# A change to a kernel

A Trainium2 kernel in Tile. Each change is traced through the code before it is run; then its result is given, and at the end why.

## The inputs

From the reference program:

~~~python
D_MODEL = 1024
BATCH = 1
SEQ = 256
DEPTH = 2
GRID_W = 64
CTX_LEN = 256
BLOCK_Q = 128
RET_CHUNK = 128
ROPE_THETA = 10000.0
EPS = 1e-6
RET_HEADS = 8
RET_HEAD_DIM = 64
GQA_HEADS = 8
GQA_KV_HEADS = 2
GQA_HEAD_DIM = 64
GQA_GROUP = GQA_HEADS // GQA_KV_HEADS
MLA_HEADS = 8
MLA_Q_RANK = 384
MLA_KV_RANK = 256
MLA_NOPE = 64
MLA_ROPE = 32
MLA_V = 64
FFN_DIM = 2816
N_EXPERTS = 8
TOP_K = 2
EXPERT_DIM = 3584
RET_W = RET_HEADS * RET_HEAD_DIM
GQA_QW = GQA_HEADS * GQA_HEAD_DIM
GQA_KW = GQA_KV_HEADS * GQA_HEAD_DIM
L0_WIDTHS = (RET_W, RET_W, RET_W, RET_W, GQA_QW, GQA_KW, GQA_KW)
L0_IN = sum(L0_WIDTHS)
L0_SPLITS = tuple(int(v) for v in np.cumsum(L0_WIDTHS)[:-1])
L1_WIDTHS = (MLA_Q_RANK, MLA_KV_RANK, MLA_ROPE)
L1_IN = sum(L1_WIDTHS)
L1_SPLITS = tuple(int(v) for v in np.cumsum(L1_WIDTHS)[:-1])
kernel_name = "hybrid_retention_gqa_mla_moe_dit"
~~~

The reference program's inputs, by name, type and shape:

~~~text
x: float32 [1, 256, 1024]
c: float32 [1, 1024]
ctx: float32 [1, 256, 1024]
c_ctx: float32 [1024]
l0_ada_w: float32 [1024, 6144]
l0_ada_b: float32 [6144]
l0_norm1_g: float32 [1024]
l0_norm2_g: float32 [1024]
l0_w_in: float32 [1024, 2816]
l0_ret_log_decay: float32 [2, 8]
l0_q_norm_g: float32 [64]
l0_k_norm_g: float32 [64]
l0_w_out: float32 [1024, 1024]
l0_ffn_w1: float32 [1024, 2816]
l0_ffn_w3: float32 [1024, 2816]
l0_ffn_w2: float32 [2816, 1024]
l1_ada_w: float32 [1024, 6144]
l1_ada_b: float32 [6144]
l1_norm1_g: float32 [1024]
l1_norm2_g: float32 [1024]
l1_w_in: float32 [1024, 672]
l1_q_lora_g: float32 [384]
l1_kv_lora_g: float32 [256]
l1_w_uq: float32 [384, 768]
l1_w_ukv: float32 [256, 1024]
l1_q_nope_g: float32 [64]
l1_q_rope_g: float32 [32]
l1_k_nope_g: float32 [64]
l1_k_rope_g: float32 [32]
l1_w_out: float32 [512, 1024]
l1_router: float32 [1024, 8]
l1_exp_w1: float32 [8, 1024, 3584]
l1_exp_w3: float32 [8, 1024, 3584]
l1_exp_w2: float32 [8, 3584, 1024]
~~~

## The kernel

This version passes the check below. Parts that the changes do not touch are left out, as marked.

~~~python
from contextlib import ExitStack
import concourse.bass as bass
import concourse.tile as tile
from concourse import mybir
from concourse.masks import make_identity
from concourse._compat import with_exitstack
F32 = mybir.dt.float32
F32R = mybir.dt.float32r
I32 = mybir.dt.int32
AF = mybir.ActivationFunctionType
ALU = mybir.AluOpType
AX = mybir.AxisListType
PSUM = bass.MemoryType.PSUM
P = 128
D = 1024
KD = D // P
# ... lines 17 to 40 left out
def hybrid_kernel(ctx: ExitStack, tc: tile.TileContext, i, out):
    nc = tc.nc
    ACT, DVE, PE = nc.scalar, nc.vector, nc.tensor
    const = ctx.enter_context(tc.tile_pool(name="const", bufs=1))
    res = ctx.enter_context(tc.tile_pool(name="res", bufs=1))
    small = ctx.enter_context(tc.tile_pool(name="small", bufs=2))
    modp = ctx.enter_context(tc.tile_pool(name="modp", bufs=1))
    units = ctx.enter_context(tc.tile_pool(name="units", bufs=2))
    psp = ctx.enter_context(tc.tile_pool(name="psp", bufs=1, space=PSUM))
    cnt = [0]
    def nm(s):
        cnt[0] += 1
        return f"{s}_{cnt[0]}"
    def psum(tag):
        return psp.tile([P, 512], F32, tag=tag, bufs=BANKS[tag], name=nm("ps"))
    def v3(ap, a):
        return ap.rearrange("p (a b) -> p a b", a=a)
    def mm(o, l, r, start, stop):
        PE.matmul(o, l, r, start=start, stop=stop)
    UR = (units, "uraw", 2)
    rings = {"raw": [UR] * 2, "H": [(units, "uH", 2)] * 2, "L": [(units, "uL", 2)] * 2}
# ... lines 62 to 65 left out
        return pool.tile([P, 2048], F32 if kind == "raw" else F32R, tag=tag, bufs=n, name=nm(tag))
    def load_unit(src, shape):
        n = shape[0] * shape[1]
        t = ring_tile("raw")
        nc.sync.dma_start(v3(t[:, :n], shape[0]), src)
        return t
    def split_to(H, L, src, inorder=False):
        h = ACT.copy(H, src)
        l = DVE.tensor_sub(L, src, H.bitcast(F32))
        if inorder:
            tc.keep_in_program_order(h)
            tc.keep_in_program_order(l)
    def split_unit(src, shape):
        n = shape[0] * shape[1]
        raw = load_unit(src, shape)
        H, L = ring_tile("H"), ring_tile("L")
# ... lines 82 to 85 left out
    def tok(t):
        return slice(t * P, (t + 1) * P)
# ... lines 88 to 94 left out
        ps = {t: psum(tag) for t, tag in zip(toks, tags)}
        for k0 in range(0, ktiles, kmax):
# ... lines 97 to 111 left out
        for _, f in rows_pieces(*args):
# ... lines 113 to 126 left out
        for _, _, f in sorted(todo, key=lambda x: x[:2]):
            f()
    def rstd(ms, n, scale=None):
# ... lines 130 to 137 left out
        DVE.tensor_scalar(ii, a.bitcast(I32), 1, None, op0=ALU.logical_shift_right)
        DVE.tensor_scalar(y.bitcast(I32), ii, -1.0, MAGIC, op0=ALU.mult, op1=ALU.add)
        DVE.tensor_scalar(a, a, -0.5, None, op0=ALU.mult)
        for _ in range(3):
# ... lines 142 to 175 left out
    class Ada:
# ... lines 177 to 186 left out
        def step(self, n=1):
            for _ in range(n):
                if self.k == KD:
                    return
                raw = self.load(self.k)
# ... lines 192 to 201 left out
        ps = psum("T")
# ... lines 203 to 220 left out
    def gate_rows(row, j0, s, pool, tag, bufs=1):
# ... lines 222 to 228 left out
    def add_gated(ps, g, xr, t, c0, cn, pool, tag="gtmp", bufs=2):
# ... lines 230 to 232 left out
    def norm_rows(xr, pool, junk=None, tag="xn", act=()):
        ms = small.tile([P, 2], F32, tag="ms", name=nm("ms"))
        xn = []
        if not junk:
            both = pool.tile([P, 2, D], F32, tag=tag, bufs=1, name=nm("xn"))
        for t in range(2):
            o = pool.tile([P, D], F32, tag=junk, bufs=1, name=nm("xn")) if junk else both[:, t, :]
            ACT.activation(o, xr[:, t, :], AF.Square, scale=1.0 / 32.0, accum_out=ms[:, t:t + 1])
            xn.append(xr[:, t, :] if junk else o)
        rs = rstd(ms, 2)
# ... lines 243 to 248 left out
    def mod_split(xn, s1, sh, s, pool, X, col0, hft="hf", kps=range(KD // 2)):
        for kp in kps:
# ... lines 251 to 254 left out
            hf = pool.tile([P, 2, 256], F32, tag=hft, bufs=2, name=nm("hf"))
            for kk in range(2):
# ... lines 257 to 262 left out
                else:
                    ACT.activation(hf[:, kk, :], src, AF.Identity, scale=s1[:, k, s:s + 1],
                                   bias=0.0 if sh is None else sh[:, k, s:s + 1])
            g, r = 2 * kp // X.per, 2 * kp % X.per
            split_to(X.hs[g][:, r:r + 2, col0:col0 + 256], X.ls[g][:, r:r + 2, col0:col0 + 256], hf)
    def softmax_rows(ps, nk, scale, pool, sums, col, bufs=3):
# ... lines 269 to 278 left out
    x_r = load_res("rx", i["x"])
# ... lines 280 to 300 left out
        ps = psum("T")
# ... lines 302 to 308 left out
    xp = ctx.enter_context(tc.tile_pool(name="xp", bufs=1))
    l0 = ctx.enter_context(ExitStack())
    la = l0.enter_context(tc.tile_pool(name="la", bufs=1))
    lt = l0.enter_context(tc.tile_pool(name="lt", bufs=2))
    X_TAGS = (("a0", "a2"), ("h0", "h1"))
    def x_tiles(n):
        return [xp.tile([P, 4, 512], F32R, tag=tg, name="x1" + tg) for tg in X_TAGS[n]]
    X = Split(*([t] for t in x_tiles(0)), 4)
    keep_rings = dict(rings)
    CB, H2, H3 = ((xp, t, 1) for t in ("xn", "h2", "h3"))
# ... lines 319 to 323 left out
        us = [ring_tile("raw") for _ in range(2)]
# ... lines 325 to 328 left out
        ps = psum(("ada", "o")[q % 2])
# ... lines 330 to 354 left out
        for kp in range(KD // 2):
# ... lines 356 to 373 left out
        hf = lt.tile([P, 512], F32, tag="hf", bufs=2, name=nm("hf"))
# ... lines 375 to 405 left out
    cb = xp.tile([P, 2048], F32, tag="xn", name="cb")
# ... lines 407 to 417 left out
    sg = res.tile([P, 4, 512], F32, tag="rc", name="sg")
    gq = {}
    ss = small.tile([P, 40], F32, tag="ss40", bufs=1, name="ss")
# ... lines 421 to 431 left out
    DVE.tensor_scalar(lg256, lgt, 256.0, None, op0=ALU.mult)
# ... lines 433 to 471 left out
    def gqa_scores(t, hp):
# ... lines 473 to 475 left out
        for hf in range(2):
# ... lines 477 to 481 left out
        rc = small.tile([P, 2], F32, tag="grc", bufs=3, name=nm("grc"))
# ... lines 483 to 495 left out
        for half in range(n // 2):
# ... lines 497 to 509 left out
            tmp = lt.tile([P, 512], F32, tag="hf", bufs=2, name=nm("osum"))
# ... lines 511 to 519 left out
    def rv_evac(u):
        def evac(t, ps):
# ... lines 522 to 526 left out
            vc = lt.tile([P, 4, 64], F32, tag="hf", bufs=2, name=nm("vc"))
            DVE.scalar_tensor_tensor(vc, mu.unsqueeze(2).to_broadcast([P, 4, 64]), -1.0 / 64.0, v, op0=ALU.mult, op1=ALU.add)
            hs = slice(4 * u, 4 * u + 4)
            for hf in range(2):
                h2 = slice(4 * u + hf, 4 * u + 4, 2)
                split_to(rv[t][:, h2, hf, :], rv[t][:, h2, 1 - hf, :], vc[:, hf::2, :])
        return evac
    def cols_chunks(w, c0, evacs):
        ws = []
        def chunk(b, n, st):
            if not ws:
                ws.extend(split_unit(w_src(w, 0, KD, c0, 256), (KD, 256)))
            if n == 0:
                st["ps"] = psum("mm")
            ps, (wh, wl) = st["ps"], ws
            if n < 2:
                for k in range(4 * n, 4 * n + 4):
                    mm(ps, wh[:, k, tok(b)], X.H(k, slice(0, 512)), k == 0, False)
                    mm(ps, wh[:, k, tok(b)], X.L(k, slice(0, 512)), False, False)
            else:
                for k in range(KD):
                    mm(ps, wl[:, k, tok(b)], X.H(k, slice(0, 512)), False, k == KD - 1)
                evacs[b](ps)
        out = []
        for b in range(2):
            st = {}
            out.append([(1, lambda b=b, n=n, st=st: chunk(b, n, st)) for n in range(3)])
# ... lines 554 to 570 left out
    for t in (2, 3, 0, 1):
        for hp in range(4):
            if (t, hp) == (3, 0):
                heads.append((0.1, lambda: gqa_pre(0)))
            heads.append((1 if t < 2 else 0.5, lambda t=t, hp=hp: gqa_scores(t, hp)))
            if heads[1:]:
                heads.append((2 if t < 2 else 1, gqa_attend))
# ... lines 578 to 585 left out
    for hf in range(2):
        nc.gpsimd.memset(ones2[64 * hf:64 * hf + 64, hf:hf + 1], 1.0)
    def ret_masks(hp):
        W = []
        for hf in range(2):
# ... lines 591 to 593 left out
            ACT.activation(wb[:, 0, :], band[:, 2, :], AF.Identity, scale=lgt[:, 8 + h:9 + h])
            DVE.scalar_tensor_tensor(wf[:, 0, :], band[:, 1, :], lgt[:, h:h + 1], wb[:, 0, :], op0=ALU.mult, op1=ALU.add)
            ACT.activation(wf[:, 0, :], wf[:, 0, :], AF.Exp)
            DVE.tensor_add(wf[:, 0, P:2 * P], wf[:, 0, P:2 * P], ident)
            ACT.activation(wf[:, 1, :], band[:, 0, :], AF.Exp, scale=lgt[:, h:h + 1], bias=lg256[:, h:h + 1])
            ACT.activation(wb[:, 1, :], band[:, 0, :], AF.Exp, scale=nlg[:, h:h + 1], bias=lg256[:, 8 + h:9 + h])
            DVE.tensor_add(wf[:, 1, :], wf[:, 1, :], wb[:, 1, :])
            W.append(wf)
        return W
    rs = {}
    PAIRS = {"xx": (0, 0, 0), "xc": (0, 1, 1), "cc": (1, 1, 0)}
    def ret_scores(hp, part):
        qs, ks, _ = PAIRS[part]
        sps = [psum("S"), psum("S")]
        for kt in range(2):
            for hf in range(2):
                pr = slice(64 * hf, 64 * hf + 64)
# ... lines 611 to 613 left out
        for hf in range(2):
            f = lt.tile([P, 512], F32, tag="hf", bufs=2, name=nm("stf"))
            for kt in range(2):
                c = slice(256 * kt, 256 * kt + 256)
                DVE.scalar_tensor_tensor(f[:, c], sps[hf][:, c], 0.125,
                                         rs["W", hp][hf][:, PAIRS[part][2], P * (1 - kt):P * (1 - kt) + 256],
                                         op0=ALU.mult, op1=ALU.mult)
            st = lt.tile([P, 2, 512], F32R, tag="pt", bufs=4, name=nm("st"))
            split_to(st[:, 0, :], st[:, 1, :], f)
            sts.append(st)
        rs[part] = sts
    def ret_out(hp, part):
        qs, ks, _ = PAIRS[part]
        if part == "xx":
            rs["o"] = [psum("o"), psum("T")]
        for hf in range(2):
            o = rs["o"][hf][:, 256 * qs:256 * qs + 256]
            for kt in range(2):
                v = rv[2 * ks + kt][:, 2 * hp + hf, :, :].rearrange("p a c -> p (a c)")
                for p in range(2):
                    mm(o, v, rs[part][hf][:, p, 256 * kt:256 * kt + 256], part != "xc" and kt == 0 and p == 0,
                       part != "xx" and kt == 1 and p == 1)
        if part == "cc":
            oT = rs["oT", hp] = lt.tile([P, 512], F32, tag="sq", bufs=2, name=nm("oT"))
            for hf in range(2):
                a, b = slice(64 * hf, 64 * hf + 64), slice(64 - 64 * hf, 128 - 64 * hf)
                ACT.copy(oT[a, :], rs["o"][hf][b, :])
                DVE.tensor_add(oT[a, :], rs["o"][hf][a, :], oT[a, :])
    def ret_norm(hp):
        sq = lt.tile([P, 512], F32, tag="hf", bufs=2, name=nm("osq"))
        ACT.activation(sq, rs["oT", hp], AF.Square, scale=0.125)
# ... lines 645 to 651 left out
        rs["gs"] = gs
    def ret_gate(hp):
        tp = psum("T")
        for t in TOK:
            transpose(tp[:, tok(t)], rs["gs"][:, t, :, :].rearrange("p h d -> p (h d)"))
        DVE.tensor_mul(sg[:, :, tok(hp)], v3(tp[:, :], 4), v3(rs["oT", hp][:, :], 4))
    wps, wun = {}, {}
    def wo_load(ch, g):
        raw = ring_tile("raw")
        r3 = v3(raw[:, :], 4)
# ... lines 662 to 667 left out
        H, L = ring_tile("H"), ring_tile("L")
        split_to(H, L, raw)
        wun[ch, g] = v3(H[:, :], 4), v3(L[:, :], 4)
    WO_TAGS = {(0, 0): "mm", (0, 1): "mm", (0, 2): "ada", (0, 3): "S", (1, 0): "o", (1, 1): "S", (1, 2): "mm", (1, 3): "mm"}
    def wo_mm(ch, g, t):
# ... lines 673 to 676 left out
        H, L = cg if g else cr
        ps, (wh, wl) = wps[ch, t], wun[ch, g]
# ... lines 679 to 683 left out
    def ret_steps(hp):
        steps = [lambda: ret_scores(hp, "xx")]
        if hp:
            steps.append(lambda: ret_norm(hp - 1))
        steps += [lambda: ret_scores(hp, "xc"), lambda: ret_out(hp, "xx")]
        if hp:
            steps.append(lambda: ret_gate(hp - 1))
        if hp < 3:
            steps.append(lambda: rs.update({("W", hp + 1): ret_masks(hp + 1)}))
        steps += [lambda: ret_scores(hp, "cc"), lambda: ret_out(hp, "xc"), lambda: ret_out(hp, "cc")]
        return [(1, f) for f in steps]
    rs["W", 0] = ret_masks(0)
    for _, f in proj[0]:
        f()
    ada2 = Ada(0, 2)
    for hp in range(3):
        if hp == 1:
            tc.keep_in_program_order(ACT.activation(sg, sg, AF.Silu))
# ... lines 702 to 705 left out
    x_r = load_res("rx", i["x"])
    cr = [xp.tile([P, 4, 512], F32R, tag=f"a{n}", name=f"cr{n}") for n in (0, 2)]
    def cr_split(hp):
        split_to(v3(cr[0][:, hp, :], 4), v3(cr[1][:, hp, :], 4), sg[:, :, tok(hp)])
# ... lines 710 to 718 left out
    c_r = load_res("rc", i["ctx"])
    def wo_end(ch, t):
        wo_mm(ch, 0, t)
        add_gated(wps[ch, t], g1x if t < 2 else g1c, x_r if t < 2 else c_r, t % 2, 512 * ch, 512, lt, "prob", 4)
# ... lines 723 to 729 left out
    sh2 = mod_shift(mT, 2, "sh2_0")
    mT = mod_T(row2)
    s2 = mod_scale(mT, 0, "l0_norm2_g", "s2_0")
    hT = [xp.tile([P, 4, 512], F32R, tag=f"h{n}", name=f"h2{n}") for n in range(4)]
    X2 = Split(hT[:2], hT[2:], 4)
    xn = norm_rows(x_r, xp)
    for t in (2, 3):
        wo_mm(1, 1, t)
    for t in (2, 3):
        mod_split(xn, s2, sh2, 0, lt, X2, 0, kps=(2 * t - 4, 2 * t - 3))
        wo_end(1, t)
    l0.close()
    xq = ctx.enter_context(tc.tile_pool(name="xq", bufs=1))
# ... lines 743 to 747 left out
    xn = norm_rows(c_r, xp, tag="a0")
    mod_split(xn, s2, sh2, 1, ft, X, 256)
# ... lines 750 to 752 left out
    ada = Ada(1, 0)
    XS, CS, ALL = slice(0, 256), slice(256, 512), slice(0, 512)
    A = None
    def ffn_act(p1, p3, b, cs):
# ... lines 757 to 760 left out
        split_to(A.H(b, cs), A.L(b, cs), a[:, :n])
    def ffn_pair(part, b0, cs):
        f0, nb, n = PARTS[part][0] + b0, min(2, PARTS[part][1] - b0), cs.stop - cs.start
        ws = [split_unit(w_src(i[w], 0, KD, f0 * P, nb * P), (KD, nb * P)) for w in ("l0_ffn_w1", "l0_ffn_w3")]
        for b in range(nb):
            pp = []
            for w in ws:
                ps = psum("mm")
                block_cols(ps[:, :n], *w, tok(b), X, cs)
                pp.append(ps)
            ffn_act(*pp, b0 + b, cs)
    def ffn_down(part, s):
        f0, nf = PARTS[part]
        for ch in range(2):
            for t, ps in rows_gemm(A, i["l0_ffn_w2"], nf, 512 * ch, 512, (2 * s, 2 * s + 1),
                                   ("S", "S") if ch == 0 else ("T", "T"), w0=f0).items():
                add_gated(ps, (g2x, g2c)[s], (x_r, c_r)[s], t % 2, 512 * ch, 512, ft)
    def new_A():
        aT = [xp.tile([P, 4, 512], F32R, tag=f"a{n}", name=nm(f"a{n}")) for n in range(4)]
        return Split(aT[:2], aT[2:], 4)
    for part in range(2):
        A = new_A()
        f0, nf = PARTS[part]
        for b0 in range(0, nf, 2):
# ... lines 785 to 796 left out
            ada.step()
        for ch in range(2):
            for t, ps in rows_gemm(A, i["l0_ffn_w2"], nf, 512 * ch, 512, TOK, ("S", "S", "T", "T"), w0=f0).items():
                add_gated(ps, g2x if t < 2 else g2c, x_r if t < 2 else c_r, t % 2, 512 * ch, 512, ft)
    row0 = ada.row()
# ... lines 802 to 804 left out
    def new_A1():
        t = [xp.tile([P, 8, 256], F32R, tag=f"a{n}", name=nm(f"a{n}")) for n in range(4)]
        return Split(t[0:1], t[1:2], 8), Split(t[2:3], t[3:4], 8, 256)
    Ax, Ac = new_A1()
    half = []
    def blk(n, s=1):
        b0, w = 2 * (n // 2), n % 2
        ws = split_unit(w_src(i[("l0_ffn_w1", "l0_ffn_w3")[w]], 0, KD, (PARTS[2][0] + b0) * P, 2 * P), (KD, 2 * P))
        ps = psum("mm")
        for b in range(2):
            block_cols(ps[:, 256 * b:256 * b + 256], *ws, tok(b), X, (XS, CS)[s])
        half.append(ps)
        if w:
            p1, p3 = half
            half.clear()
# ... lines 820 to 823 left out
            split_to(A.hs[0][:, b0:b0 + 2, :], A.ls[0][:, b0:b0 + 2, :], v3(a[:, :], 2))
# ... lines 825 to 832 left out
    h3x = [xq.tile([P, KD, 256], F32R, tag=f"xp{n}", name=f"h3x{n}") for n in range(2)]
# ... lines 834 to 844 left out
    mk = [xp.tile([96, 8, 256], F32, tag=f"a{2 * n}", name=f"mk{n}") if n == 0 else None for n in range(2)]
    mv = [xp.tile([P, 2, 2, 512], F32R, tag=f"a{2 * n + 1}", name=f"mv{n}") if n == 0 else None for n in range(2)]
    def lora_T(rows, n, gname, X):
        for b in range(n // P):
# ... lines 849 to 853 left out
            ACT.activation(f, tp[:, :256], AF.Identity, scale=vecT[:, g0:g0 + 1])
            split_to(X.H(b, slice(0, 256)), X.L(b, slice(0, 256)), f)
    def lora(ps, n):
        ms = small.tile([P, 2], F32, tag="ms", name=nm("lms"))
        rows = []
        for t in range(2):
            r = ft.tile([P, 384], F32, tag="lr", bufs=2, name=nm("lr"))
            ACT.activation(r[:, :n], ps[t][:, :n], AF.Square, accum_out=ms[:, t:t + 1])
            rows.append(r)
        rs = rstd(ms, 2, 1.0 / n)
        for t in range(2):
            ACT.activation(rows[t][:, :n], ps[t][:, :n], AF.Identity, scale=rs[:, t:t + 1])
# ... lines 866 to 879 left out
    def rope_keys(s):
# ... lines 881 to 885 left out
        rs = rstd(ms, 2, 1.0 / 32.0)
        DVE.tensor_mul(k, k, rs.unsqueeze(2).to_broadcast([P, 2, 32]))
# ... lines 888 to 894 left out
    def kv_mm(CK, s, tt, ws, tags):
        wh, wl = ws
        for ch in range(2):
            cs = slice(512 * ch, 512 * ch + 512)
# ... lines 899 to 901 left out
    def kv_rows(pp, s, tt, kr_, rs2=None):
# ... lines 903 to 905 left out
        for ch in range(2):
            ACT.activation(s3[:, 4 * ch:4 * ch + 4, :], v3(pp[ch][:, :], 4)[:, :, :64], AF.Square, scale=0.125)
        DVE.reduce_sum(kss, s3, axis=AX.X)
        rs = rstd(kss, 8, 1.0 if rs2 is None else rs2[1][:, tt:tt + 1])
        ACT.copy(kr_[:, :, 64:], krr[:, 2 * s + tt, :].unsqueeze(1).to_broadcast([P, 8, 32]))
        for ch in range(2):
            hs = slice(4 * ch, 4 * ch + 4)
            u, rb = v3(pp[ch][:, :], 4)[:, :, :64], rs[:, hs].unsqueeze(2).to_broadcast([P, 4, 64])
            if rs2 is None:
                DVE.tensor_mul(kr_[:, hs, :64], u, rb)
            else:
                DVE.scalar_tensor_tensor(kr_[:, hs, :64], u, rs2[0][:, tt:tt + 1], rb, op0=ALU.mult, op1=ALU.mult)
        for ch in range(2):
            u = v3(pp[ch][:, :], 4)[:, :, 64:]
            H, L = (v3(mv[s][:, p, tt, 256 * ch:256 * ch + 256], 4) for p in range(2))
            if rs2 is None:
                split_to(H, L, u)
            else:
                r = rs2[0][:, tt:tt + 1]
                ACT.activation(H, u, AF.Identity, scale=r)
                DVE.scalar_tensor_tensor(L, u, r, H.bitcast(F32), op0=ALU.mult, op1=ALU.subtract)
# ... lines 927 to 938 left out
    def q_rows(pp, t):
# ... lines 940 to 945 left out
        DVE.tensor_scalar(qss[:, :8], qss[:, :8], 0.5, None, op0=ALU.mult)
        rs = rstd(qss, 16, 1.0 / 32.0)
        qr_ = kr_tile()
        for ch in range(2):
            u = v3(pp[ch][:, :384], 4)
            hs = slice(4 * ch, 4 * ch + 4)
            DVE.tensor_mul(qr_[:, hs, :64], u[:, :, :64], rs[:, hs].unsqueeze(2).to_broadcast([P, 4, 64]))
            DVE.tensor_mul(qr_[:, hs, 64:], u[:, :, 64:],
                           rs[:, 8 + 4 * ch:12 + 4 * ch].unsqueeze(2).to_broadcast([P, 4, 32]))
# ... lines 955 to 964 left out
    def kr_tile(tag="gx", bufs=1):
        if tag == "xn":
            return v3(xp.tile([P, 2048], F32, tag=tag, name=nm("krx"))[:, :768], 8)
        return v3(fa.tile([P, D], F32, tag=tag, bufs=bufs, name=nm("krx"))[:, :768], 8)
    blk(0)
    blk(1)
    xn = norm_rows(x_r, xp)
    mod_split(xn, s1, sh1, 0, ft, X3, 0)
    shc = [small.tile([P, KD], F32R, tag=f"shc{n}", bufs=1, name=f"shc{n}") for n in range(2)]
    split_to(*shc, sh1[:, :, 1])
    SHC = SplitRow(*shc)
    blk(2)
    ps_k, ps_b = [psum("S") for _ in range(2)], psum("o")
    for k0 in (0, 4):
        ws = split_unit(w_src(w_in1, k0, 4, 384, 288), (4, 288))
        for t in range(2):
            unit_rows(ps_k[t][:, :288], X3, *ws, k0, 4, KD, tok(t))
        unit_rows(ps_b[:, :288], SHC, *ws, k0, 4, KD, tok(0))
# ... lines 983 to 988 left out
    ps_q = rows_gemm(X3, w_in1, KD, 0, 384, (0, 1), ("o", "ada"))
# ... lines 990 to 995 left out
    pk = kv_mm(CK, 0, 0, ws, ("S", "S"))
    lora_T(rows_q, 384, "l1_q_lora_g", CQ)
    k0 = kv_rows(pk, 0, 0, kr_tile())
    pk = kv_mm(CK, 0, 1, ws, ("o", "ada"))
    blk(5)
    k1 = kv_rows(pk, 0, 1, kr_tile("xn"))
    ws = [split_unit(w_src(i["l1_w_uq"], 0, 3, 384 * ch, 384), (3, 384)) for ch in range(2)]
    blk(6)
    kv_T(k0, 0, 0)
    q0 = q_rows(q_mm(0, ws, ("S", "S")), 0)
    blk(7)
    kv_T(k1, 0, 1)
    mqt = xp.tile([96, 2, 4, 256], F32, tag="xn", name="mq")
    mq = [mqt[:, n, :, :] for n in range(2)]
    pq = q_mm(1, ws, ("o", "ada"))
    f0, nf = PARTS[2]
    msc = small.tile([P, 2, 2], F32, tag="msc", bufs=1, name="msc")
    h3c = [xp.tile([P, KD, 256], F32R, tag=f"h{n}", name=f"h3c{n}") for n in range(2)]
    C3 = Split(h3c[:1], h3c[1:], KD)
    rings["raw"] = [UR] * 2 + [(xq, "xp0", 1), (xq, "xp1", 1), (xp, "h2", 1)]
    ada1 = Ada(1, 1)
    ada1.step(2)
    def c_half(ch, pss):
        for t, ps in pss.items():
            add_gated(ps, g2c, c_r, t % 2, 512 * ch, 512, ft)
        for t in range(2):
            o = ft.tile([P, 512], F32, tag="a", bufs=2, name=nm("csq"))
            ACT.activation(o, c_r[:, t, 512 * ch:512 * ch + 512], AF.Square, scale=1.0 / 32.0,
# ... lines 1024 to 1030 left out
    pc = rows_gemm(A, i["l0_ffn_w2"], nf, 512, 512, (2, 3), ("S", "S"), w0=f0)
# ... lines 1032 to 1035 left out
    ps_k = [psum("mm") for _ in range(2)]
# ... lines 1037 to 1045 left out
    rs = rstd(ms, 2)
    rows, ms = [], small.tile([P, 2], F32, tag="ms", name=nm("cms"))
    for t in range(2):
        r = ft.tile([P, 384], F32, tag="lr", bufs=2, name=nm("lr"))
        DVE.scalar_tensor_tensor(r[:, :256], ps_k[t][:, :256], rs[:, t:t + 1], cbias[:, :256], op0=ALU.mult, op1=ALU.add)
        rows.append(r)
# ... lines 1052 to 1054 left out
    for t in range(2):
        DVE.scalar_tensor_tensor(krr[:, 2 + t, :], ps_k[t][:, 256:288], rs[:, t:t + 1], cbias[:, 256:288],
                                 op0=ALU.mult, op1=ALU.add)
# ... lines 1058 to 1063 left out
    mk[1] = xp.tile([96, 8, 256], F32, tag="a2", name="mk1")
    mv[1] = xp.tile([P, 2, 2, 512], F32R, tag="a3", name="mv1")
# ... lines 1066 to 1068 left out
    pk = [kv_mm(CK, 1, tt, ws, (("S", "S"), ("mm", "mm"))[tt]) for tt in range(2)]
    ada1.step(2)
    kc = [kv_rows(pk[0], 1, 0, kr_tile(), (rs2, rs2q))]
    row1 = ada1.row()
    ada2 = Ada(1, 2, "o")
    ada2.step(2)
    kv_T(kc[0], 1, 0)
    kc.append(kv_rows(pk[1], 1, 1, kr_tile(), (rs2, rs2q)))
    ada2.step(2)
    kv_T(kc[1], 1, 1)
    fts.close()
# ... lines 1080 to 1087 stand in the diff
    mqueue = []
    def mla_scores(t, h):
        if h % 2 == 0:
            st["sum", t, h // 2] = small.tile([P, 2], F32, tag="msum", name=nm("msum"))
        ps = psum("S")
        for s in range(2):
            mm(ps[:, 256 * s:256 * s + 256], mq[h // 4][:, h % 4, tok(t)], mk[s][:, h, :], True, True)
        mqueue.append(softmax_rows(ps, 512, 96.0 ** -0.5, lt, st["sum", t, h // 2], h % 2, 4))
    def mla_attend(t, hp, between):
        pr = [mqueue.pop(0) for _ in range(2)]
        rc = small.tile([P, 2], F32, tag="mrc", name=nm("mrc"))
        DVE.reciprocal(rc, st["sum", t, hp])
        rw = lt.tile([P, 2, 64], F32, tag="rw", bufs=1, name=nm("rw"))
        DVE.tensor_copy(rw, rc.unsqueeze(2).to_broadcast([P, 2, 64]))
        pts = []
        for half in range(2):
            tp = psum("T")
            for j in range(2):
                for hf in range(2):
                    transpose(tp[:, tok(2 * j + hf)], pr[hf][:, tok(2 * half + j)])
            pt = lt.tile([P, 2, 512], F32R, tag="probT", bufs=2, name=nm("probT"))
            split_to(pt[:, 0, :], pt[:, 1, :], tp)
            pts.append(pt)
            if between:
                between.pop(0)()
        o_ps = psum("o")
        mm(o_ps[:, 256:384], rw.rearrange("p a b -> p (a b)"), ident, True, True)
        for kt in range(4):
            r = slice(256 * (kt % 2), 256 * (kt % 2) + 256)
# ... lines 1117 to 1124 left out
        for hf in range(2):
            r = slice(64 * hf, 64 * hf + 64)
            DVE.tensor_mul(ov[r, :], o_ps[r, tok(hf)], rb[r, :])
        split_to(o12[:, 0, hp, tok(t)], o12[:, 1, hp, tok(t)], ov)
    wo_raw = []
    def w_out_gated(c):
        raw = load_unit(w_src(i["l1_w_out"], 0, 4, 512 * c, 512), (4, 512))
        for k in range(4):
            nc.gpsimd.tensor_mul(raw[:, 512 * k:512 * k + 512], raw[:, 512 * k:512 * k + 512], g1x[:, 512 * c:512 * c + 512])
        wo_raw.append(raw)
    def out_proj(t, hp):
        if "w" not in st:
            st["w"] = []
            for raw in wo_raw:
                H, L = ring_tile("H"), ring_tile("L")
                split_to(H, L, raw)
                st["w"].append((v3(H[:, :], 4), v3(L[:, :], 4)))
        if hp == 0:
            st["ops"] = [psum("mm") for _ in range(2)]
        for ch in range(2):
            wh, wl = st["w"][ch]
            ps = st["ops"][ch]
# ... lines 1147 to 1163 left out
    ACT.activation(zero, ident, AF.Copy, scale=0.0)
    def route(t, also=lambda n: None):
        ms = small.tile([P, 2], F32, tag="ms2", name=nm("ms2"))
        for ch in range(2):
            cs = slice(512 * ch, 512 * ch + 512)
            DVE.tensor_add(x_r[:, t, cs], x_r[:, t, cs], st["ops"][ch])
            o = fa.tile([P, 512], F32, tag="ck", name=nm("xsq"))
            ACT.activation(o, x_r[:, t, cs], AF.Square, scale=1.0 / 32.0, accum_out=ms[:, ch:ch + 1])
        also(0)
        tT = fa.tile([P, KD, P], F32, tag="cq", name="tT")
        for ch in range(2):
            tp = psum("T")
            for k in range(4):
                transpose(tp[:, tok(k)], x_r[:, t, tok(4 * ch + k)])
            ACT.copy(tT[:, 4 * ch:4 * ch + 4, :], v3(tp[:, :], 4))
        also(1)
        if t == 0:
            st["rt"] = psum("ada")
        lps = st["rt"][:, NE * t:NE * t + NE]
        for k in range(KD):
# ... lines 1184 to 1190 stand in the diff
        eq = small.tile([P, NE, NE], F32, tag="req", bufs=1, name=nm("req"))
        lj = lg[:, t, :].unsqueeze(1).to_broadcast([P, NE, NE])
        le = lg[:, t, :].unsqueeze(2).to_broadcast([P, NE, NE])
        DVE.tensor_tensor(gt, lj, le, op=ALU.is_gt)
        DVE.tensor_tensor(eq, lj, le, op=ALU.is_equal)
        DVE.tensor_mul(eq, eq, tri)
        DVE.tensor_add(gt, gt, eq)
        DVE.reduce_sum(rank[:, t, :], gt, axis=AX.X)
        DVE.tensor_scalar(sel[:, t, :], rank[:, t, :], 1.5, None, op0=ALU.is_lt)
        st["rs", t] = rs
        pps = st["rt"][:, NE * (t + 2):NE * (t + 3)]
        tmp = const.tile([P, NE], F32, tag="rtmp", name=nm("rtmp"))
        DVE.tensor_scalar(tmp, sel[:, t, :], -4096.0, 4096.0, op0=ALU.mult, op1=ALU.add)
        also(3)
        for t_ in range(t + 1):
            mm(pps, trit[:, t - t_, :], sel[:, t_, :], t_ == 0, t_ == t)
# ... lines 1207 to 1214 stand in the diff
        if e:
            tc.keep_in_program_order(ins)
    def gather_mm(ps, S, kp, ts):
# ... lines 1218 to 1238 stand in the diff
    pairs = [(t, hp) for t in range(2) for hp in range(4)]
    ada2.step(2)
    for hf in range(2):
        mla_scores(0, hf)
    row2 = ada2.row()
    for n, (t, hp) in enumerate(pairs):
        nxt = [lambda q=q, hf=hf: mla_scores(q[0], 2 * q[1] + hf) for q in pairs[n + 1:n + 2] for hf in range(2)]
        mla_attend(t, hp, nxt)
        if n < 2:
            w_out_gated(n)
        if n == 1:
            s2 = mod_scale(mod_T(row2), 0, "l1_norm2_g", "s2_1")
            DVE.tensor_mul(routS, rout, s2[:, :, 0:1].to_broadcast([P, KD, NE]))
            lps = psum("ada")
            for k in range(KD):
                mm(lps[:, :NE], sh2[:, k, 0:1].to_broadcast([P, P]), rout[:, k, :], k == 0, k == KD - 1)
# ... lines 1255 to 1265 left out
    rings["raw"], ringpos["raw"] = [UR] * 2, 0
    first = [(load_unit(w_src(i["l1_exp_w1"][0], k0, 4, 0, 512), (4, 512)), ring_tile("H"), ring_tile("L")) for k0 in (0, 4)]
# ... lines 1268 to 1270 left out
    gathers = {1: [(0, "S")], 2: [(1, "S")], 3: [(2, "o"), (3, "mm")]}
    def fill(n):
        for kp, tag in gathers.get(n, ()):
            gather_first(kp, tag)
        for p, u, c in quarters.get(n, ()):
            raw, H, L = first[u]
            cs = slice(512 * c, 512 * c + 512)
            if p == "H":
                ins = ACT.copy(H[:, cs], raw[:, cs])
            else:
                ins = DVE.tensor_sub(L[:, cs], raw[:, cs], H[:, cs].bitcast(F32))
            tc.keep_in_program_order(ins)
    fill(-1)
    route(1, fill)
# ... lines 1285 to 1291 stand in the diff
    outv = rows_view(out)
    g2 = {}
    def weights():
        for m, r in ((m1, 0.0), (m2, 1.0)):
            tc.keep_in_program_order(DVE.tensor_scalar(m, rank, r, None, op0=ALU.is_equal))
        v1 = const.tile([P, 2], F32, tag="v1", name="v1")
        v2 = const.tile([P, 2], F32, tag="v2", name="v2")
        tmp = const.tile([P, 2, NE], F32, tag="rtmp", name="rtmp2")
        DVE.tensor_mul(tmp, m1, lg)
        DVE.reduce_sum(v1, tmp, axis=AX.X)
        DVE.tensor_mul(tmp, m2, lg)
        DVE.reduce_sum(v2, tmp, axis=AX.X)
# ... lines 1304 to 1307 left out
        DVE.tensor_scalar(wt1, e2, 1.0, None, op0=ALU.add)
# ... lines 1309 to 1314 left out
    def count():
        ps = psum("ada")
        for t in range(2):
            tc.keep_in_program_order(PE.matmul(ps[:, :NE], trit[:, 1, :], sel[:, t, :], start=t == 0, stop=t == 1))
        cmax = const.tile([P, 1], F32, tag="cmax", name="cmax")
        tc.keep_in_program_order(DVE.reduce_max(cmax, ps[:, :NE], axis=AX.X))
        DVE.tensor_copy(cmi, cmax)
    def moe(half):
        STs, xe, Ss = {}, {}, {}
        def gather_begin(e):
            if e == 0 and half == 0:
                Ss[e] = S0
            else:
                Ss[e] = modp.tile([P, 2, 2, P], F32R, tag="adab", name=nm("S"))
                for t in range(2):
                    select(Ss[e], half, e, t)
            for ee in range(2):
                xe[e + ee] = xp.tile([P, 2, KD, P], F32R, tag=("a1", "a3", "h3")[(e + ee) % 3], name=nm("xe"))
        def gather_S(e):
            tp = psum("T")
            for ee in range(2):
                for t in range(2):
                    transpose(tp[:, tok(2 * ee + t)], Ss[e][:, t, ee, :].bitcast(F32))
            for ee in range(2):
                s = mo.tile([P, 256], F32R, tag="ST", bufs=4, name=nm("ST"))
                ACT.copy(s, tp[:, 256 * ee:256 * ee + 256])
                STs[e + ee] = s
        def gather_step(e, kp, tag=None):
            if e == 0 and half == 0:
                ps = first_ps[kp]
                gather_mm(ps, Ss[e], kp, (1,))
            else:
                ps = psum(tag or ("ada", "o")[kp % 2])
                gather_mm(ps, Ss[e], kp, (0, 1))
            hf = hf_tile(kp, tag)
            for kk in range(2):
                k = 2 * kp + kk
                o = ps[:, 256 * kk:256 * kk + 256]
                if tag and kk:
                    DVE.tensor_scalar(hf[:, kk, :], o, s2[:, k, 0:1], sh2[:, k, 0:1], op0=ALU.mult, op1=ALU.add)
                else:
                    ACT.activation(hf[:, kk, :], o, AF.Identity, scale=s2[:, k, 0:1], bias=sh2[:, k, 0:1])
            def split(ee, pin=False):
                x_ = xe[e + ee]
                split_to(x_[:, 0, 2 * kp:2 * kp + 2, :], x_[:, 1, 2 * kp:2 * kp + 2, :], hf[:, :, tok(ee)], pin)
            split(0)
            if not tag:
                split(1)
            return split
        def hf_tile(kp, tag):
            if tag:
                if kp % 2 == 0:
                    spare.append(mo.tile([P, 2, 2, 256], F32, tag="aa", bufs=2, name=nm("mhf")))
                return spare[-1][:, kp % 2, :, :]
            return mo.tile([P, 2, 256], F32, tag="hf", name=nm("mhf"))
        spare, seconds = [], []
        def transposed(a):
            tp = psum("T")
            for b in range(4):
                transpose(tp[:, tok(b)], a[:, tok(b)])
            aa = mo.tile([P, 2, 4, P], F32R, tag="aa", bufs=2, name=nm("aa"))
            split_to(aa[:, 0, :, :], aa[:, 1, :, :], v3(tp[:, :], 4))
            return aa
        def second(e, j, aa, yps, then=None):
            for u in range(2):
                if u and then:
                    then()
                r0 = (4 * j + 2 * u) * P
                wh, wl = split_unit(i["l1_exp_w2"][e, r0:r0 + 2 * P, :].rearrange("(k p) c -> p k c", p=P), (2, D))
                for ch in range(2):
                    cs = slice(512 * ch, 512 * ch + 512)
                    for k in range(2):
                        b = 2 * u + k
                        mm(yps[ch], aa[:, 0, b, :], wh[:, k, cs], j == 0 and b == 0, False)
                        mm(yps[ch], aa[:, 1, b, :], wh[:, k, cs], False, False)
                for ch in range(2):
                    cs = slice(512 * ch, 512 * ch + 512)
                    for k in range(2):
                        b = 2 * u + k
                        mm(yps[ch], aa[:, 0, b, :], wl[:, k, cs], False, j == NJ - 1 and b == 3)
        def second_last(e, j, aa, yps):
            y = mo.tile([P, 2, D], F32R, tag="y", name=nm("y"))
            for ch in range(2):
                cs = slice(512 * ch, 512 * ch + 512)
                for b0, n in ((0, 4),) if ch == 0 else ((0, 2), (2, 2)):
                    wh, wl = split_unit(w_src(i["l1_exp_w2"][e], 4 * j + b0, n, 512 * ch, 512), (n, 512))
                    for b in range(n):
                        mm(yps[ch], aa[:, 0, b0 + b, :], wh[:, b, :], False, False)
                        mm(yps[ch], aa[:, 1, b0 + b, :], wh[:, b, :], False, False)
                    for b in range(n):
                        mm(yps[ch], aa[:, 0, b0 + b, :], wl[:, b, :], False, b0 + b == 3)
                y_parts(yps, (ch,), y)
                scatter(e, y, (("o", "ada"), ("mm", "mm"))[ch], (ch,))
                for t in range(2):
                    nc.sync.dma_start(outv[:, t, cs], x_r[:, t, cs])
        def y_parts(yps, chs=(0, 1), y=None):
            if y is None:
                y = mo.tile([P, 2, D], F32R, tag="y", name=nm("y"))
            for ch in chs:
                cs = slice(512 * ch, 512 * ch + 512)
                g = mo.tile([P, 512], F32, tag="hf", name=nm("yg"))
                DVE.tensor_mul(g, yps[ch], g2[ch])
                split_to(y[:, 0, cs], y[:, 1, cs], g)
            return y
        def scatter(e, y, tags=("o",), chs=(0, 1)):
            n = 0
            for t in range(2):
                for ch in chs:
                    cs = slice(512 * ch, 512 * ch + 512)
                    ps = psum(tags[n % len(tags)])
                    n += 1
                    l = STs[e][:, tok(t)]
                    mm(ps, l, y[:, 0, cs], True, False)
                    mm(ps, l, y[:, 1, cs], False, True)
                    DVE.scalar_tensor_tensor(x_r[:, t, cs], ps, gat[:, t, e:e + 1], x_r[:, t, cs],
# ... lines 1430 to 1436 stand in the diff
            if half == 0:
                fill(6 + kp)
        ready = [(v3(H[:, :], 4), v3(L[:, :], 4)) for _, H, L in first] if half == 0 else []
        pend, yst, yps = None, None, None
        for e in range(NE):
            for j in range(NJ):
                x_ = xe[e]
                XE = Split([x_[:, 0, :, :]], [x_[:, 1, :, :]], KD)
                pp = []
                for wi, w in enumerate((i["l1_exp_w1"], i["l1_exp_w3"])):
                    ps = psum("mm")
                    for k0 in (0, 4):
                        wh, wl = ready.pop(0) if ready else split_unit(w_src(w[e], k0, 4, 512 * j, 512), (4, 512))
                        unit_rows(ps, XE, wh, wl, k0, 4, KD, tok(0))
                        if seconds and wi == 1:
                            for _ in range(2):
                                seconds.pop(0)(1, True)
                        if wi == 0 and k0 == 0:
                            if pend is not None:
                                pend = (pend[0], pend[1], transposed(pend[2]), pend[3])
                            if yst is not None and j == 1:
                                scatter(*yst)
                                yst = None
                        if wi == 0 and k0 == 4 and e % 2 == 1 and e < NE - 1:
                            if j == 1:
                                gather_begin(e + 1)
                            if 2 <= j < 6:
                                gather_step(e + 1, j - 2)
                            if j == 6:
                                gather_S(e + 1)
                    pp.append(ps)
                a = mo.tile([P, 512], F32, tag="a", name=nm("ma"))
                tc.keep_in_program_order(ACT.activation(a, pp[0], AF.Silu))
                DVE.tensor_mul(a, a, pp[1])
                if e == 0 and j == 0:
                    gather_S(0)
                if half == 0 and e == 0 and j == 1:
                    weights()
                    count()
                    for ch in range(2):
# ... lines 1477 to 1481 left out
                if end:
                    aa = []
                    def then():
                        aa.append(transposed(a))
                if pend is not None:
# ... lines 1487 to 1489 left out
                if j == 0:
                    yps = [psum("S"), psum("S")]
                pend = (e, j, a, yps)
        second_last(pend[0], pend[1], aa[0], pend[3])
# ... lines 1494 to 1520 left out
def kernel(**inputs):
# ... lines 1522 to 1533 left out
    out = nc.dram_tensor("out_0_dram", (1, NT, D), F32, kind="ExternalOutput").ap()
# ... lines 1535 to 1538 left out
~~~

## The check

Each version is built for the chip and then run in the instruction-level simulator with its race detector on. The run must end, and the outputs must be finite and agree with the reference within bounds. A version can fail by a data race, a semaphore race, a deadlock, NaN or inf, wrong values, a read of memory that it has not written, or a refusal by the build. The simulator fills memory that was never written with NaN and refuses most reads of bytes that still belong to an earlier tile. Tile gives a tile its slot at its first write; tiles of one tag take their slots in the order in which the code first writes them, while other ready work may be reordered; a deadlock over slots is found when the kernel is built.

## Change 1, to the kernel above

~~~diff
--- before.py
+++ after.py
@@ -1080,8 +1080,7 @@
     lt = l1.enter_context(tc.tile_pool(name="l1t", bufs=2))
     o12 = xp.tile([P, 2, 4, 256], F32R, tag="h3", name="o12")
     O = Split([o12[:, 0, :, :]], [o12[:, 1, :, :]], 4)
-    xnL = res.tile([P, 2, D], F32R, tag="rc", name="xnL")
-    xnH = xq.tile([P, 2, D], F32R, tag="xp0", name="xnH")
+    xn2 = res.tile([P, 2, D], F32, tag="rc", name="xn2")
     routS = fa.tile([P, KD, NE], F32, tag="routS", name="routS")
     shR = fa.tile([P, NE], F32, tag="shR", name="shR")
     st = {}
@@ -1184,7 +1183,7 @@
             mm(lps, tT[:, k, :], routS[:, k, :], k == 0, k == KD - 1)
         DVE.tensor_add(ms[:, 0:1], ms[:, 0:1], ms[:, 1:2])
         rs = rstd(ms[:, 0:1], 1)
-        ACT.activation(xnH[:, t, :], x_r[:, t, :], AF.Identity, scale=rs)
+        ACT.activation(xn2[:, t, :], x_r[:, t, :], AF.Identity, scale=rs)
         also(2)
         DVE.scalar_tensor_tensor(lg[:, t, :], lps, rs, shR, op0=ALU.mult, op1=ALU.add)
         gt = small.tile([P, NE, NE], F32, tag="rgt", bufs=1, name=nm("rgt"))
@@ -1207,8 +1206,6 @@
         DVE.tensor_add(pos[:, t, :], tmp, pps)
         select(S0, 0, 0, t)
         also(4)
-        if t == 0:
-            xn_low(0)
     def select(S, half, e, t):
         ins = DVE.tensor_tensor(S[:, t, :, :], iota[:, half, :].unsqueeze(1).to_broadcast([P, 2, P]),
                                 pos[:, t, e:e + 2].unsqueeze(2).to_broadcast([P, 2, P]), op=ALU.is_equal)
@@ -1218,21 +1215,14 @@
         for kk in range(2):
             o = ps[:, 256 * kk:256 * kk + 256]
             for t in ts:
-                for x_ in (xnH, xnL):
-                    mm(o, x_[:, t, tok(2 * kp + kk)], S[:, t, :, :].rearrange("p a b -> p (a b)"),
-                       len(ts) == 2 and x_ is xnH and t == 0,
-                       x_ is xnL and t == 1 and (kk == 1 or len(ts) == 2))
+                mm(o, xn2[:, t, tok(2 * kp + kk)], S[:, t, :, :].rearrange("p a b -> p (a b)").bitcast(F32),
+                   len(ts) == 2 and t == 0, t == 1 and (kk == 1 or len(ts) == 2))
     first_ps = []
     def gather_first(kp, tag):
         ps = psum(tag)
         tc.keep_in_program_order(PE.matmul(ps, zero, zero[:, 0:1].to_broadcast([P, 512]), start=True, stop=False))
         gather_mm(ps, S0, kp, (0,))
         first_ps.append(ps)
-    def xn_low(t):
-        for c in range(0, D, 512):
-            cs = slice(c, c + 512)
-            tc.keep_in_program_order(DVE.scalar_tensor_tensor(
-                xnL[:, t, cs], x_r[:, t, cs], st["rs", t], xnH[:, t, cs].bitcast(F32), op0=ALU.mult, op1=ALU.subtract))
     g1x = gate_rows(row1, 0, 0, fa, "gc")
     sh2 = mod_shift(mod_T(row1), 2, "sh2_1")
     S0 = modp.tile([P, 2, 2, P], F32R, tag="adab", name="S0")
@@ -1285,7 +1275,7 @@
     table(AF.Silu)
     l1.close()
     mo = ctx.enter_context(tc.tile_pool(name="mo", bufs=1))
-    steady = [UR] * 2 + [(xq, "xp1", 1)] + [(xp, t, 1) for t in ("h0", "h1", "h2", "a0", "a2", "xn")] + [(mo, "raw", 2)] * 2
+    steady = [UR] * 2 + [(xq, "xp1", 1), (xq, "xp0", 1)] + [(xp, t, 1) for t in ("h0", "h1", "h2", "a0", "a2", "xn")] + [(mo, "raw", 2)] * 2
     H3, Y = (xp, "h3", 1), (mo, "y", 1)
     rings["raw"] = (steady + [H3, Y]) * 3 + steady + [H3] + steady * 80
     ringpos["raw"] = 2
@@ -1430,7 +1420,6 @@
                                              op0=ALU.mult, op1=ALU.add)
         gather_begin(0)
         if half == 0:
-            xn_low(1)
             fill(5)
         for kp in range(KD // 2):
             seconds.append(gather_step(0, kp, ("ada", "o", "S", "S")[kp]))
~~~

### Trace

1. The diff, hunk by hunk.
 - Hunk 1: `xnL` (pool res, tag "rc") and `xnH` (pool xq, tag "xp0") go. `xn2` [P, 2, 1024] F32 takes "rc", 8192 bytes per partition.
 - Hunk 2: the ACT write in `route` goes to `xn2`.
 - Hunk 3: `xn_low(0)` goes from the end of `route(0)`.
 - Hunk 4: `gather_mm` issues one matmul per (kk, t) instead of two, with `S` bitcast to F32. `xn_low` is deleted.
 - Hunk 5: `steady` gains `(xq, "xp0", 1)`. The raw ring sequence after it shifts.
 - Hunk 6: `xn_low(1)` goes from `moe`.

2. Is `xn2` large enough, and free when written? `xnL` was also [P, 2, D] at 4 bytes under "rc", so the size is equal. The earlier "rc" tile is `c_r`. The first write of the tag moves from `xn_low(0)` to the ACT in the middle of `route(0)`. The printed uses of `c_r` end in `c_half`, before `kv_rows` and the MLA pairs. Nothing in `route(0)` before the ACT reads `c_r`, so no slot cycle arises.

3. Are both halves of `xn2` written before they are read? `route(t)` writes `xn2[:, t, :]`. `gather_first` calls `gather_mm(..., (0,))`, and its printed call sites, `fill(1)` to `fill(3)`, come from `route(1, fill)`, after `route(0)`. `gather_step` uses `(1,)` for e == 0 and both t later, after `route(1)`. The bytes are there under that name.

4. Accumulation flags. In `gather_first` the zero matmul opens the whole 512-column bank with start. `gather_mm` with ts=(0,) then has start False (len is 1) and stop False. With ts=(1,) stop is `t == 1 and kk == 1`, the last matmul in the bank. With ts=(0,1), start falls at t=0 for each kk. The second start, at kk=1, clears the bits of the whole bank per the Trainium skill's PSUM page, but the kk=0 columns are complete by then and their data stays. The flags close.

5. Are the operands legal? Both are 4-byte SBUF tiles, stationary 128 columns, moving 256. `S...bitcast(F32)` is a view of the same bytes, and `gather_S` reads S the same way into a transpose. S holds 0 or 1 and each selected column picks one row, so one fp32 product replaces H plus L. The numbers should hold.

6. What waits go with `xn_low`? Its pinned DVE instructions wrote only `xnL`, which no longer exists. `st["rs", t]` becomes unused, which is harmless.

7. Now the ring. The old `steady` has 2 + 1 + 6 + 2 = 11 entries, the new one 12. `rings["raw"] = (steady + [H3, Y]) * 3 + steady + [H3] + steady * 80`, with `ringpos["raw"] = 2`. The body of `ring_tile` is partly left out; the list and position imply that it takes the entries in turn.
 - Old H3 positions: 11, 24, 37, 50. Old Y: 12, 25, 38.
 - New H3 positions: 12, 26, 40, 54. New Y: 13, 27, 41.

8. Does a shifted H3 or Y meet another tile of its tag? Loads in `moe(0)`: NJ = 3584 / 512 = 7. For e=0, j=0, four units are used, two come from `ready`, so two are loaded: positions 2, 3. Each later j takes 2 for w1, 2 for w3 and 2 from `second` for the previous j (`pend`). So e=0, j=1..6 take 36, positions 4 to 39. Then e=1, j=0 takes 40 to 45, j=1 takes 46 to 51, and j=2 begins at 52.

9. Y first. `y_parts` for e=0 follows the `second` of e=0, j=6, which runs in e=1, j=0 with loads 44 and 45. The last new Y raw is 41, the second w1 unit of that trip, before `y` is written. That unit is split and released without needing `y`. Y closes.

10. H3 next. `xe[2]` takes tag ("a1", "a3", "h3")[2] = "h3", made in `gather_begin(2)` at e=1, j=1, and first written by `gather_step(2, 0)` at e=1, j=2, under `wi == 0 and k0 == 4`, after loads 52 and 53. Old position 50 is a load of the `second` in e=1, j=1, ahead of that write. New position 54 is the first w3 unit of e=1, j=2, just behind that write: `split(0)` writes `xe[e + ee]`, which is `xe[2]`, in the one-slot tag "h3".

11. Can load 54 get the slot? First writes of one tag keep code order, so `xe[2]` takes it first. It is released only after its last reader, the `unit_rows` of e=2, j=6. Load 54 must wait for those reads.

12. Can those reads happen without load 54? The w3 psum of e=1, j=2 needs unit 54. Its H and L come from `uH` and `uL`, two slots each, first written in code order, so the units of e=2 queue behind unit 54's split. `gather_step(2, 1..3)`, which fills the rest of `xe[2]`, is in j=3..5. Every unit of e=2 comes after 54. The wait closes on itself: load 54 waits for the release of `xe[2]`, that waits for the e=2 matmuls, and they wait for H tiles behind load 54.

13. Could reordering let the DMA go ahead? Other ready work may move, but not the order of first writes within "h3". Could the count be short? One more raw load before e=1, j=2 would put position 54 ahead of the `xe[2]` write. Lines 1477 to 1481 and 1487 to 1489 are left out; the printed `for ch in range(2)` before the first leads to `g2`, and `pend` handling implies one `second` call. The old list fits the count: it stops its H3 at 50 and gives no Y after `y` is in use.

14. The new "xp0" entry itself: first at position 3. Earlier "xp0" tiles were raw weights or `h3x`, both finished by then, and 8192 bytes fit the tag.

15. Weighing: the arithmetic change holds by steps 2 to 6. The shifted fourth H3 is a certain cycle on the printed count, on every schedule, and the build should find it. The remaining doubt is an unseen ring load. The forecast is a deadlock over the "h3" slot.

Verdict before the run: it deadlocks (chance of passing: 14 in 100).

### Result

The version deadlocked.

~~~text
DeadlockException: Deadlock detected!
Tile h3_1567_9165 (needed by I-9166, InstDMACopy from kernel.py::70) is waiting for a slot of tag 'h3' of pool 'xp' (bufs=1); all of that tag's slots are held by xe_1539_9029.
Tile uraw_1620_9449 (needed by I-9450, InstDMACopy from kernel.py::70) is waiting for a slot of tag 'uraw' of pool 'units' (bufs=2); all of that tag's slots are held by uraw_1570_9183, uraw_1574_9204.
Tile xp1_1627_9488 (needed by I-9489, InstDMACopy from kernel.py::70) is waiting for a slot of tag 'xp1' of pool 'xq' (bufs=1); all of that tag's slots are held by xp1_1577_9222.
Tile xp0_1631_9507 (needed by I-9508, InstDMACopy from kernel.py::70) is waiting for a slot of tag 'xp0' of pool 'xq' (bufs=1); all of that tag's slots are held by xp0_1581_9241.
Tile h0_1636_9533 (needed by I-9534, InstDMACopy from kernel.py::70) is waiting for a slot of tag 'h0' of pool 'xp' (bufs=1); all of that tag's slots are held by h0_1586_9267.
Tile h1_1642_9564 (needed by I-9565, InstDMACopy from kernel.py::70) is waiting for a slot of tag 'h1' of pool 'xp' (bufs=1); all of that tag's slots are held by h1_1592_9298.
Tile h2_1645_9582 (needed by I-9583, InstDMACopy from kernel.py::70) is waiting for a slot of tag 'h2' of pool 'xp' (bufs=1); all of that tag's slots are held by h2_1595_9316.
Tile a0_1649_9603 (needed by I-9604, InstDMACopy from kernel.py::70) is waiting for a slot of tag 'a0' of pool 'xp' (bufs=1); all of that tag's slots are held by a0_1599_9337.
Tile a2_1652_9621 (needed by I-9622, InstDMACopy from kernel.py::70) is waiting for a slot of tag 'a2' of pool 'xp' (bufs=1); all of that tag's slots are held by a2_1602_9355.
Tile xn_1656_9640 (needed by I-9641, InstDMACopy from kernel.py::70) is waiting for a slot of tag 'xn' of pool 'xp' (bufs=1); all of that tag's slots are held by xn_1606_9374.
[cut]
~~~

## Trying a fix

Steps 10 to 12 found it: `h3_1567_9165` is load 54 and `xe_1539_9029` is `xe[2]`; the other printed waits queue behind, and the message is cut. The repair must keep the ring out of "h3" after load 53; dropping the fourth `H3` does so and keeps "xp0".

~~~diff
--- before.py
+++ after.py
@@ -1278,5 +1278,5 @@
     steady = [UR] * 2 + [(xq, "xp1", 1), (xq, "xp0", 1)] + [(xp, t, 1) for t in ("h0", "h1", "h2", "a0", "a2", "xn")] + [(mo, "raw", 2)] * 2
     H3, Y = (xp, "h3", 1), (mo, "y", 1)
-    rings["raw"] = (steady + [H3, Y]) * 3 + steady + [H3] + steady * 80
+    rings["raw"] = (steady + [H3, Y]) * 3 + steady * 80
     ringpos["raw"] = 2
     outv = rows_view(out)
~~~

The last ring tiles in "h3" and "y" are now 40 and 41, before `xe[2]` and `y` are first written; load 54 becomes a `uraw` tile. The list still has 3 * 14 + 80 * 12 = 1002 entries, above the roughly 670 loads of two halves, and no pool grows. What could still show is a fault hidden by the build: the fp32 gather's values or a left-out use of "xp0". Both seem unlikely. Chance of passing: 88 in 100.

The patched version passed the check.

The run confirms that dropping the fourth `H3` cures the deadlock; for the check, values held too, but nothing was run on a chip. The raw ring gives up one loan of "h3"; "xp0" and the fp32 gather stay. "The repair must keep the ring out of "h3" after load 53" is too strong: a load in e=3, j=0 could borrow it between the last reads of `xe[2]` and the first write of `xe[5]`.

## Why change 1 failed

The deciding rule is Tile's stated slot order: first writes of one tag follow code order, so in a one-slot tag a later tile waits for the earlier tile's last use. Before the change the 11-entry `steady` put the fourth `H3` at 50, a load of `second` in e=1, j=1. That unit could be split and released before `xe[2]` was written.

On a chip. The build stops while the instructions are being ordered, so no program exists and nothing reaches a chip.

The trace in hindsight. Steps 7, 8 and 10 to 12 decided it. Recounted, the positions agree, and the patched version's pass bears out that the fourth `H3` was the fault. One detail of step 2 is false: `c_half` comes before only the `kv_rows` calls with s=1, since `k0` and `k1` are made before it is defined. Nothing rests on that, because `c_half` still comes before the MLA pairs and `route(0)`.

Step 13's doubt about a hidden raw load is settled by the message. Step 12's link through `uH` and `uL` stays likely, since the printed part of the message does not show those tags. The failing version never ran, so steps 2 to 6 were first tested by the patched version: its outputs agreed with the reference within the bounds.

To carry over. When the number of entries in a list of buffer slots taken in turn changes, recount the position of every one-off entry that borrows another tile's tag. In a one-slot tag, check for each such load and that tile that the last use of whichever is written first does not wait on the other.
